# A change to a kernel

A Trainium2 kernel in raw Bass. Each change is traced through the code before it is run; then its result is given, and at the end why.

## The inputs

From the reference program:

~~~python
D_MODEL = 1024
BATCH = 1
SEQ = 512
DEPTH = 2
DEC_BATCH = 8
DEC_SEQ = 1
PAST_LEN = 512
PAGE_SIZE = 128
DEPTH_A = DEPTH // 2
DEPTH_B = DEPTH - DEPTH_A
A_HEAD = 64
A_HEADS = D_MODEL // A_HEAD
LORA_DECAY = 64
LORA_AAA = 64
LORA_MV = 32
LORA_GATE = 160
LNX_EPS = 64e-5
WINDOWS = (128, 512, 2048)
DILATIONS = (1, 4, 16)
N_GROUPS_B = len(WINDOWS)
B_HEAD = 64
B_HEADS_PER_GROUP = D_MODEL // B_HEAD
B_KV_HEADS = 4
B_REP = B_HEADS_PER_GROUP // B_KV_HEADS
QBLOCK = 128
N_BUCKETS = 32
MAX_DISTANCE = 2048
MOE_GROUPS = 4
MOE_EXPERTS_PER_GROUP = 4
MOE_EXPERTS = MOE_GROUPS * MOE_EXPERTS_PER_GROUP
MOE_TOP_K = 2
MOE_HIDDEN = 512
ALPHA = (2.0 * DEPTH) ** 0.25
BETA = (8.0 * DEPTH) ** -0.25
LN_EPS = 1e-5
kernel_name = 'yoco_rwkv7_dilated_hmoe_step'
~~~

The reference program's inputs, by name, type and shape:

~~~text
x_prompt: float32 [1, 512, 1024]
x_sample: float32 [8, 1, 1024]
state_a_wkv: float32 [1, 8, 16, 64, 64]
state_a_shift: float32 [1, 8, 1024]
cache_kv_g0: float32 [8, 128, 2, 4, 64]
cache_kv_g1: float32 [8, 512, 2, 4, 64]
cache_kv_g2: float32 [8, 512, 2, 4, 64]
ln_g: float32 [2, 2, 1024]
ln_b: float32 [2, 2, 1024]
a_mu: float32 [1, 6, 1024]
a_w_rkv: float32 [1, 3, 1024, 1024]
a_w0: float32 [1, 1024]
a_w1: float32 [1, 1024, 64]
a_w2: float32 [1, 64, 1024]
a_a0: float32 [1, 1024]
a_a1: float32 [1, 1024, 64]
a_a2: float32 [1, 64, 1024]
a_v0: float32 [0, 1024]
a_v1: float32 [0, 1024, 32]
a_v2: float32 [0, 32, 1024]
a_g1: float32 [1, 1024, 160]
a_g2: float32 [1, 160, 1024]
a_k_k: float32 [1, 1024]
a_k_a: float32 [1, 1024]
a_r_k: float32 [1, 16, 64]
a_lnx_g: float32 [1, 1024]
a_lnx_b: float32 [1, 1024]
a_w_o: float32 [1, 1024, 1024]
b_w_kv: float32 [1024, 3, 2, 4, 64]
b_w_q: float32 [1, 1024, 3072]
b_w_o: float32 [1, 1024, 1024]
rel_bias: float32 [32, 48]
moe_w_gc: float32 [2, 1024, 4]
moe_b_gc: float32 [2, 4]
moe_w_gf: float32 [2, 1024, 4, 4]
moe_b_gf: float32 [2, 4, 4]
moe_w_gate: float32 [2, 16, 1024, 512]
moe_w_up: float32 [2, 16, 1024, 512]
moe_w_down: float32 [2, 16, 512, 1024]
~~~

## The kernel

This version passes the check below. Parts that the changes do not touch are left out, as marked.

~~~python
import math
from contextlib import ExitStack
import numpy as np
import concourse.bass as bass
from concourse import mybir
F32 = mybir.dt.float32
I32 = mybir.dt.int32
U32 = mybir.dt.uint32
ACT = mybir.ActivationFunctionType
ALU = mybir.AluOpType
AX = mybir.AxisListType.X
D = 1024
SEQ = 512
REQ = 8
ROWS = SEQ + REQ
TILES = 5
KT = D // 128
HALF = ROWS // 2
HEADS = 16
HD = 64
PAIRS = HEADS // 2
CHUNK = 64
CHUNKS = SEQ // CHUNK
EXPERTS = 16
# ... lines 25 to 27 left out
LN_EPS = 1e-5
# ... lines 29 to 32 left out
DECAY = -math.exp(-0.5)
RING = 6
# ... lines 35 to 37 left out
EXTRA = 8
SLOT = 2048
CAP = 96
SUBS = CAP // 32
# ... lines 42 to 45 left out
def tile_rows(t):
    return 128 if t < 4 else REQ
# ... lines 48 to 84 left out
    own = [(0, True)] * 3
# ... lines 86 to 89 left out
def constants():
# ... lines 91 to 93 left out
    c.add("ident", np.eye(128, dtype=np.float32))
# ... lines 95 to 114 left out
    c.add("valid", np.stack([(np.arange(128) < tile_rows(t)) for t in range(TILES)], 1).astype(np.float32))
    e = np.arange(EXPERTS, dtype=np.float32)
# ... lines 117 to 119 left out
    c.add("carry", np.repeat((np.arange(EXPERTS * (TILES + 1)) % (TILES + 1) != 0).astype(np.float32)[None], 128, 0))
    c.add("steps", np.repeat((CAP + SPILL * np.arange(7, dtype=np.float32))[None], 128, 0))
    c.add("spillno", np.repeat(np.repeat(np.arange(SPILLS, dtype=np.float32), EXPERTS)[None], 128, 0))
    return c
class Core:
    def __init__(self, nc, stack, io):
# ... lines 126 to 132 stand in the diff
        self.slots = [self.ring[:, i] for i in range(RING)]
        self.landed = [nc.alloc_semaphore(f"weights_landed{i}") for i in range(RING + EXTRA)]
        self.slot_free = nc.alloc_semaphore("weight_slot_free")
        self.router = self.sb(stack, "router", [128, 2, KT, 32])
        self.router_bias = self.sb(stack, "router_bias", [128, 2, 20])
        self.router_landed = nc.alloc_semaphore("router_landed")
        self.table = self.dram("rows", [ROWS, D])
        self.tokens = self.dram("tokens", [ROWS, D])
        self.tokens_stored = nc.alloc_semaphore("tokens_stored")
        self.lists = self.dram("lists", [PLACES, 1], I32)
        self.ids = self.sb(stack, "ids", [128, TILES], I32)
        self.no_ids = self.sb(stack, "no_ids", [128, PLACES // 128], I32)
        self.expert_out = self.dram("expert_out", [PLACES, D])
# ... lines 146 to 151 left out
    def sem(self, name):
        self.names += 1
        self.phase.append(self.nc.alloc_semaphore(f"{name}_{self.names}"))
        return self.phase[-1]
# ... lines 156 to 159 left out
    def sb(self, stack, name, shape, dt=F32):
        self.names += 1
        return stack.enter_context(self.nc.sbuf_tensor(f"{name}_{self.names}", shape, dt))
# ... lines 163 to 165 left out
    def c(self, name, rows=128):
        at, n = self.layout.at[name]
        return self.const[0:rows, at:at + n]
    def att(self, table, name, rows=128):
# ... lines 170 to 197 left out
class Feed:
    def __init__(self, core, chunks):
        self.core, self.chunks = core, chunks
# ... lines 201 to 210 left out
    def upto(self, sp, used_here, stop, pool=range(RING)):
        core = self.core
        while core.issued < stop and core.held_by[core.oldest(pool)] < core.used_at_block + used_here:
            view, src = self.chunks[core.issued]
            core.load_chunk(sp, view, src, pool)
def time_mix_projections(core, vecs, out, kk, feed, low_dram):
    nc, ps, io = core.nc, core.banks, core.io
    with ExitStack() as own:
# ... lines 219 to 225 left out
        order = ("r", "w", "a", "g", "k", "v")
# ... lines 227 to 233 left out
        pair = lambda job, h: ps[2 * (job % 4) + h]
        upper, lower = slice(0, 64), slice(64, 128)
        S = core.sem
# ... lines 237 to 248 left out
        core.used_at_block = core.used
        with nc.Block() as block:
            @block.sync
            def _(sp):
# ... lines 253 to 269 left out
                for lo in range(SPILL_AT, PLACES, 128):
                    sp.dma_start(core.expert_out[lo:lo + 128, :], core.const[:, 0:D]).then_inc(filled, 16)
# ... lines 272 to 277 left out
            def _(pool):
                pool.memset(core.no_ids[:, :], 0).then_inc(no_ids_made, 1)
                for l in range(2):
                    pool.dma_start(core.router[:, l, :, 0:4], io["moe_w_gc"][l].rearrange("(k p) g -> p k g", p=128)).then_inc(core.router_landed, 16)
                    pool.dma_start(core.router[:, l, :, 4:20], io["moe_w_gf"][l].rearrange("(k p) g e -> p k (g e)", p=128)).then_inc(core.router_landed, 16)
                    pool.dma_start(core.router_bias[:, l, 0:4], io["moe_b_gc"][l:l + 1].to_broadcast([128, 4])).then_inc(core.router_landed, 16)
                    pool.dma_start(core.router_bias[:, l, 4:20], io["moe_b_gf"][l:l + 1].rearrange("o g e -> o (g e)").to_broadcast([128, 16])).then_inc(core.router_landed, 16)
            @block.tensor
            def _(pe):
                ident = core.c("ident")
                pe.wait_ge(ident_in, 16)
                for t in range(TILES):
# ... lines 290 to 294 left out
                    for kt in range(KT):
                        bank = ps[2 * (t % 4) + kt // 4]
# ... lines 297 to 300 left out
                pe.transpose(ps[2][:, 0:104], vrows, ident[0:104, 0:104]).then_inc(vec_turned, 1)
# ... lines 302 to 401 left out
            def _(dve):
                def turn(t):
                    n = tile_rows(t)
                    dve.wait_ge(turned, t + 1)
                    src = ps[2 * (t % 4)][:, :].rearrange("p (q t) -> p q t", q=4)[:, :, 0:n]
# ... lines 407 to 421 left out
                def gain(kt):
# ... lines 423 to 466 left out
            def _(act):
                act.dma_start(vrows[0:48, :], io["a_mu"][0].rearrange("c (k p) -> (c k) p", p=128)).then_inc(vectors_in, 16)
                at = 48
                for name in ("a_w0", "a_a0", "a_k_k", "a_k_a", "a_r_k", "a_lnx_g", "a_lnx_b"):
                    src = io[name][0]
                    src = src.rearrange("(k a) b -> k (a b)", a=2) if name == "a_r_k" else src.rearrange("(k p) -> k p", p=128)
                    act.dma_start(vrows[at:at + 8, :], src).then_inc(vectors_in, 16)
                    at += 8
                for t in range(TILES):
                    n = tile_rows(t)
                    act.wait_ge(turned, t + 1)
                    src = ps[2 * (t % 4) + 1][:, :].rearrange("p (q t) -> p q t", q=4)[:, :, 0:n]
# ... lines 479 to 522 left out
def time_mix_chunks(core, f, kk):
    nc, ps, io = core.nc, core.banks, core.io
    QUADS = PAIRS // 2
    with ExitStack() as own:
# ... lines 527 to 562 left out
        S = core.sem
# ... lines 564 to 575 left out
        rows = (slice(0, 64), slice(64, 128))
        ident = core.c("ident")
# ... lines 578 to 588 left out
        with nc.Block() as block:
# ... lines 590 to 876 left out
            def _(act):
# ... lines 878 to 884 left out
                def copy_t(k, l):
                    act.wait_ge(t_turned, 5 * k + l)
                    src = ps[2][:, :].rearrange("p (q t) -> p q t", q=PAIRS)
# ... lines 888 to 919 left out
                def copy_vector(n):
                    act.wait_ge(vec_turned, n + 1)
                    for h in range(2):
                        act.activation(halves[2 * n + h][0:REQ], ps[5 + h][0:REQ, :], ACT.Exp if names[n][0] == "w" else ACT.Copy,
                                       scale=DECAY if names[n][0] == "w" else 1.0).then_inc(vec_copied, 1)
# ... lines 925 to 1021 left out
def time_mix_gate(core, vecs, f, kk, rows, feed, low_dram):
    nc, ps, io = core.nc, core.banks, core.io
    y, yc, root, r, k, v = f["w"], f["a"], kk, f["r"], f["k"], f["v"]
    with ExitStack() as own:
# ... lines 1026 to 1028 left out
        S = core.sem
        low_in, rows_in = S("gate_weights_landed"), S("rows_landed")
        scaled, product = S("r_scaled"), S("rk_product")
        centred, summed, varied, gated = S("centred"), S("bonus_summed"), S("variance"), S("gate_product")
# ... lines 1033 to 1035 left out
        core.used_at_block = core.used
        with nc.Block() as block:
# ... lines 1038 to 1056 left out
            def _(pe):
                def centre(kt):
# ... lines 1059 to 1104 left out
            def _(act):
                def spread(kt):
                    act.wait_ge(centred, kt + 1)
                    for h in range(2):
                        act.activation(root[:, kt, half(h)], ps[h][:, 0:HALF], ACT.Square, scale=0.125)
                    for h in range(2):
                        ins = act.activation(yc[:, kt, half(h)], ps[h][:, 0:HALF], ACT.Copy)
                    ins.then_inc(squared, 1)
# ... lines 1113 to 1153 left out
def request_products(pe, bank, x, w, at=0):
# ... lines 1155 to 1185 left out
def output_norm(core, own, z, rows, layer, feed, stop, final_rows, x, early_slots, L):
    nc, ps, io = core.nc, core.banks, core.io
    order = (4, 0, 1, 2, 3)
    wr, br = core.router[:, layer], core.router_bias[:, layer]
    gain, shift = core.sb(own, "gain", [128, D]), core.sb(own, "shift", [128, D])
    stats, mv = core.sb(own, "stats", [128, TILES, 4, 6]), core.sb(own, "mv", [128, TILES, 4])
    shift_rows, shift_part, base = core.sb(own, "shift_rows", [KT, 128]), core.sb(own, "shift_part", [128, 20]), core.sb(own, "logit_base", [128, 20])
    spread = core.sb(own, "shift_spread", [128, KT, 20])
    S = core.sem
    mm, added, req, req_added = S("out_product"), S("out_added"), S("request_product"), S("request_added")
    got, st, ag, root = S("norm_weights"), S("norm_stats"), S("norm_aggregated"), S("norm_root")
    scaled, final, turned, kept = S("norm_scaled"), S("norm_final"), S("rows_turned"), S("turned_kept")
# ... lines 1198 to 1203 left out
        core.used_at_block = used_at_block
# ... lines 1205 to 1209 left out
        core.used_at_block = used_at_block + 4
    def tensor(pe):
# ... lines 1212 to 1236 left out
        for t in range(4):
            for q in range(4):
                if t:
                    pe.wait_ge(added, 4 * (t - 1) + q + 1)
                if t == 0 and q == 1:
                    pe.wait_ge(sh, 16)
                    pe.transpose(ps[7][:, 0:KT], shift_rows[:, :], core.c("ident")[0:KT, 0:KT]).then_inc(sh_turned, 1)
# ... lines 1244 to 1262 left out
    def vector(dve):
# ... lines 1264 to 1279 left out
        def scale(i):
# ... lines 1281 to 1284 left out
            dve.bn_aggr(mv[0:n, t, 0:2], stats[0:n, t, 0:parts].rearrange("p a b -> p (a b)")).then_inc(ag, 1)
            dve.wait_ge(ag, 3 * i + 1)
            dve.tensor_scalar(mv[0:n, t, 3:4], mv[0:n, t, 1:2], LN_EPS, None, ALU.add).then_inc(ag, 1)
            dve.wait_ge(ag, 3 * i + 2)
            dve.reciprocal(mv[0:n, t, 3:4], mv[0:n, t, 3:4]).then_inc(ag, 1)
            if i == 0:
                dve.wait_ge(got, 32)
            for h in range(2):
                r = rows[0:n, t, half(h)]
                dve.scalar_tensor_tensor(r, r, mv[0:n, t, 0:1], gain[0:n, half(h)], ALU.subtract, ALU.mult).then_inc(scaled, 1)
        def finish(i, h):
            t = order[i]
            n = tile_rows(t)
            if h == 0:
                dve.wait_ge(root, i + 1)
            dve.wait_ge(turned, 2 * i + h + 1)
            dve.scalar_tensor_tensor(final_rows[0:n, t, half(h)], rows[0:n, t, half(h)], mv[0:n, t, 2:3], shift[0:n, half(h)],
                                     ALU.mult, ALU.add).then_inc(final, 1)
        def logits(i):
# ... lines 1304 to 1306 left out
            dve.scalar_tensor_tensor(L[0:n, t, :], ps[4][0:n, 20 * t:20 * t + 20], mv[0:n, t, 2:3], base[0:n, :], ALU.mult, ALU.add).then_inc(lset, 1)
# ... lines 1308 to 1315 left out
        dve.tensor_reduce(shift_part[:, :], spread[:, :, :].rearrange("p k c -> p c k"), AX, ALU.add).then_inc(sp_made, 1)
# ... lines 1317 to 1336 left out
    def scalar(act):
        def roots(i):
            t = order[i]
            n = tile_rows(t)
            act.wait_ge(ag, 3 * i + 3)
            act.activation(mv[0:n, t, 2:3], mv[0:n, t, 3:4], ACT.Sqrt).then_inc(root, 1)
        def keep(i, h):
# ... lines 1344 to 1346 left out
            src = ps[6 + h][:, :].rearrange("p (q t) -> p q t", q=4)[:, :, 0:n]
            act.activation(x[:, 4 * h:4 * h + 4, t * 128:t * 128 + n], src, ACT.Copy).then_inc(kept, 1)
        act.dma_start(shift_rows[:, :], io["ln_b"][layer, 0, :].rearrange("(k p) -> k p", p=128)).then_inc(sh, 16)
        act.dma_start(gain[:, :], io["ln_g"][layer, 0:1, :].to_broadcast([128, D])).then_inc(got, 16)
        act.dma_start(shift[:, :], io["ln_b"][layer, 0:1, :].to_broadcast([128, D])).then_inc(got, 16)
# ... lines 1352 to 1381 left out
def expert_layer(core, own, v_x, L, ahead, rows, x, layer, stores, feed, stop, next_stop, kv=None):
    nc, ps, io = core.nc, core.banks, core.io
    xe = [core.sb(own, f"xe{i}", [128, D]) for i in range(2)]
    xT = core.sb(own, "xT", [128, KT, CAP])
    sg = core.sb(own, "sg", [128, SUBS, 128])
    hid = core.sb(own, "hid", [128, SUBS, 128])
    hT = core.sb(own, "hT", [128, SUBS, 128])
    yo = [core.sb(own, f"yo{i}", [128, SUBS, 256]) for i in range(2)]
    v_y = core.sb(own, "spill_y", [128, 2, 256])
    plan = {"slots": core.sb(own, "slots", [128, 2, TILES], I32), "weights": core.sb(own, "weights", [128, 2, TILES]),
            "expert": core.sb(own, "expert", [128, SPILLS], I32), "spills": core.sb(own, "spills", [128, 1], I32)}
    every = range(RING + EXTRA)
# ... lines 1394 to 1405 left out
    lists = core.sb(own, "lists", [128, EXPERTS], I32)
    v_list = core.sb(own, "spill_list", [128, 1], I32)
    cnt = core.sb(own, "cnt", [128, 5, 16])
    sf = core.sb(own, "sf", [128, 2, TILES])
    ef = core.sb(own, "ef", [128, SPILLS])
    over = hid[:, :, :].rearrange("p u k -> p (u k)")[:, 0:112].rearrange("p (e k) -> p e k", e=16)
    ge = hT[:, :, :].rearrange("p u k -> p (u k)")[:, 0:16 * SPILLS].rearrange("p (w e) -> p w e", e=16)
# ... lines 1413 to 1418 stand in the diff
    d, ex, rk, scat = core.sem("route_dve"), core.sem("route_exp"), core.sem("ranks"), core.sem("ids_scattered")
    listed, lists_made, lists_landed, ids_made = core.sem("listed"), core.sem("first_lists_made"), core.sem("lists_landed"), core.sem("ids_made")
    xl, xt, xc = [core.sem(f"expert_rows_landed{i}") for i in range(2)], core.sem("x_turned"), core.sem("x_copied")
    gu, sd, gd, hd = core.sem("gate_up"), core.sem("sigmoid"), core.sem("gated"), core.sem("hidden")
    ht, hc = core.sem("hidden_turned"), core.sem("hidden_copied")
    yd, yc, ys = core.sem("down"), core.sem("down_copied"), [core.sem(f"down_stored{i}") for i in range(2)]
    v = {n: core.sem("spill_" + n) for n in ("x_turned", "x_copied", "gate_up", "sigmoid", "gated", "hidden",
                                             "turned", "h_copied", "down", "y_copied", "stored", "slot_free", "list_landed", "x_landed", "passed", "begun")}
    v_landed = [core.sem(f"spill_weights_landed{j}") for j in range(6)]
    got, st, ag, root = core.sem("norm_weights"), core.sem("norm_stats"), core.sem("norm_aggregated"), core.sem("norm_root")
    gat, sums = [[core.sem(f"pair_gathered{t}_{k}") for k in range(2)] for t in range(TILES)], core.sem("combine_sums")
    totals, centre, squares = core.sem("row_sums"), core.sem("row_centre"), core.sem("row_squares")
    scaled, final, out = core.sem("norm_scaled"), core.sem("norm_final"), core.sem("norm_stored")
    turned, kept = core.sem("rows_turned"), core.sem("turned_kept")
    req, req_added, mm, ev = core.sem("kv_request_product"), core.sem("kv_request_added"), core.sem("kv_product"), core.sem("kv_copied")
    k_turned, k_kept = core.sem("k_turned"), core.sem("k_copied")
    steps = {}
    turned_in = (2, 7)
    kv_banks = ((0, 1, 2), (3, 4, 7))
    count = {"n": 0}
# ... lines 1439 to 1444 stand in the diff
    spill_rows = lambda at: core.expert_out[bass.ds(at, SPILL), :].rearrange("(s t) (r c) -> r t s c", t=32, r=4)
    def vector(dve):
        def step(ins, name=None):
            ins.then_inc(d, 1)
# ... lines 1449 to 1452 left out
        def by_tile(a):
            return a.rearrange("p (o e) -> p o e", o=1).to_broadcast([128, TILES, a.shape[1]])
        step(dve.memset(chosen[:, 0, :], 0.0))
        by_group = lambda a: a.rearrange("p (t o) -> p t o", o=1).to_broadcast([128, 5 * TILES, 4])
# ... lines 1457 to 1460 left out
        rank4 = core.c("rank16")[:, 0:4].rearrange("p (o e) -> p o e", o=1).to_broadcast([128, 5 * TILES, 4])
        for k, (src, top, of) in enumerate(((scores, best, first_of), (less, second, second_of))):
            if k:
                step(dve.scalar_tensor_tensor(less, first_of, 3.0 * NEG, scores, ALU.mult, ALU.add))
            step(dve.tensor_reduce(one(top), each(src), AX, ALU.max))
            step(dve.tensor_tensor(each(of), each(src), by_group(top), ALU.is_equal))
# ... lines 1467 to 1469 left out
        step(dve.tensor_tensor(tiles(group), tiles(first_of)[:, :, 0:4], one(core.c("valid")).to_broadcast([128, TILES, 4]), ALU.mult))
        picked = lambda a: a.rearrange("p t (g e) -> p t g e", g=4)
        in_group = tiles(group).rearrange("p t (g o) -> p t g o", o=1).to_broadcast([128, TILES, 4, 4])
        step(dve.tensor_tensor(chosen[:, 1:TILES + 1, :], tiles(first_of)[:, :, 4:20], tiles(second_of)[:, :, 4:20], ALU.add))
        step(dve.tensor_tensor(picked(chosen[:, 1:TILES + 1, :]), picked(chosen[:, 1:TILES + 1, :]), in_group, ALU.mult), "selected")
        step(dve.tensor_tensor(g[:, :, :, 0], L[:, :, 0:4], tiles(best)[:, :, 0:1].to_broadcast([128, TILES, 4]), ALU.subtract), "group_logits")
# ... lines 1476 to 1511 left out
        step(dve.tensor_tensor(one(plan["weights"][:, 1, :]), one(plan["weights"][:, 0, :]), s[:, :, 7:8], ALU.mult))
# ... lines 1513 to 1518 left out
        def take(e):
            if e:
                dve.wait_ge(gu, SUBS * e)
            for h in range(2):
                dve.wait_ge(xt, 2 * e + h + 1)
                dve.tensor_copy(xT[:, 4 * h:4 * h + 4, :], ps[5 + h][:, :].rearrange("p (q t) -> p q t", q=4)[:, :, 0:CAP]).then_inc(xc, 1)
        def gated(e, u):
# ... lines 1526 to 1529 left out
            if e:
                dve.wait_ge(ht, i - SUBS + 1)
            dve.tensor_tensor(hid[:, u], sg[:, u], ps[u][:, 128:256], ALU.mult).then_inc(hd, 1)
        def take_hidden(e):
            dve.wait_ge(ht, SUBS * e + SUBS)
            dve.tensor_copy(hT[:, :, :], ps[7][:, 0:128 * SUBS].rearrange("p (u k) -> p u k", u=SUBS)).then_inc(hc, SUBS)
        take(0)
        for e in range(EXPERTS):
            gated(e, 0)
            gated(e, 1)
            if e + 1 < EXPERTS:
# ... lines 1541 to 1543 left out
            if e == 3:
                dve.wait_ge(core.tokens_stored, 16 * TILES * (layer + 1))
            if 3 <= e < 3 + TILES:
                r = rows[0:tile_rows(e - 3), e - 3, :]
                dve.tensor_scalar(r, r, ALPHA, None, ALU.mult).then_inc(sums, 1)
        dve.memset(eps[:, :], LN_EPS).then_inc(eps_set, 1)
        n = spills(dve)
        with dve.Fori(0, SPILLS) as i:
            with dve.If(i < n):
                dve.wait_ge(v["x_turned"], i + 2)
                for h in range(2):
                    ins = dve.tensor_copy(xT[:, 4 * h:4 * h + 4, 0:SPILL], ps[5 + h][:, :].rearrange("p (q t) -> p q t", q=4)[:, :, 0:SPILL])
# ... lines 1556 to 1564 left out
        def statistics(i):
            t = order[i]
            n = tile_rows(t)
            r = rows[0:n, t, :]
            for k in range(2):
# ... lines 1570 to 1603 stand in the diff
                r = keys_values[1][0:REQ, 512 * h:512 * h + 512]
                dve.tensor_copy(r, ps[kv_banks[1][h]][0:REQ, :]).then_inc(req_added, 1)
                for g in range(1, 4):
                    dve.wait_ge(req_added, 4 * h + g)
                    dve.tensor_tensor(r, r, ps[kv_banks[1][h]][32 * g:32 * g + REQ, :], ALU.add).then_inc(req_added, 1)
        def keep_keys(u, i):
            t = order[i]
            n = tile_rows(t)
            for h in range(2):
                dve.wait_ge(k_turned, 2 * u + h + 1)
                dst = kF[:, :, :, :].rearrange("p g a r -> p (g a) r")[:, 3 * h:3 * h + 3]
                src = ps[5 + h][:, 0:384].rearrange("p (j r) -> p j r", j=3)
                plain = 3 if t == 4 else 2 * (1 - h)
                if plain:
                    ins = dve.tensor_copy(dst[:, 0:plain, t * 128:t * 128 + n], src[:, 0:plain, 0:n])
                if plain < 3:
                    by_class = dst[:, plain:3, 0:SEQ].rearrange("p j (c t i) -> p j t c i", c=4, t=4)[:, :, t]
                    ins = dve.tensor_copy(by_class, src[:, plain:3].rearrange("p j (i c) -> p j c i", c=4))
# ... lines 1622 to 1624 left out
        if kv:
            kF, v0 = kv
            for i in range(TILES):
                statistics(i)
                normalise(i)
            keep_keys(0, 0)
            add_requests()
# ... lines 1632 to 1641 stand in the diff
        gate = io["moe_w_gate"][layer].rearrange("e (k p) n -> e p k n", p=128)
# ... lines 1643 to 1649 stand in the diff
        with sp.Fori(0, SPILLS) as i:
            with sp.If(i < n):
                e = sp.value_load(plan["expert"][0:1, bass.ds(i, 1)], min_val=0, max_val=EXPERTS - 1)
                pick = lambda w: w[bass.ds(e, 1)].rearrange("o p k n -> (o p) k n")
                sp.wait_ge(scat, 16 * 2 * TILES)
# ... lines 1655 to 1664 left out
        for i in range(TILES + 1):
            if i < TILES:
                t = order[i]
                sp.wait_ge(final, i + 1)
                for dst in stores(t):
                    sp.dma_start(dst, rows[0:tile_rows(t), t, :]).then_inc(out, 16)
                    count += 16
            if kv and i == 1:
                feed.upto(sp, 6 * EXPERTS, next_stop + len(QUERY_SLOTS), QUERY_SLOTS)
            if kv and i:
                t = order[i - 1]
                sp.wait_ge(ev if t < 4 else req_added, 3 * (t + 1) if t < 4 else 12)
                for g in range(3):
# ... lines 1678 to 1684 left out
                    sp.dma_start(dst, keys_values[i - 1][0:tile_rows(t), g * 512:(g + 1) * 512]).then_inc(out, 16)
                    count += 16
        sp.wait_ge(out, count)
    def scalar(act):
        act.wait_ge(d, steps["group_logits"])
        act.activation(g[:, :, :, 1], g[:, :, :, 0], ACT.Exp).then_inc(ex, 1)
        act.wait_ge(d, steps["pair_logit"])
        act.activation(s[:, :, 7:8], s[:, :, 5:6], ACT.Exp).then_inc(ex, 1)
        def sigmoid(e):
            for u in range(SUBS):
                i = SUBS * e + u
                act.wait_ge(gu, i + 1)
                if e:
                    act.wait_ge(hd, i - SUBS + 1)
                act.activation(sg[:, u], ps[u][:, 0:128], ACT.Sigmoid).then_inc(sd, 1)
        def results(e):
            if e >= 2:
                act.wait_ge(ys[e % 2], 64 * (e // 2))
            for u in range(SUBS):
                i = SUBS * e + u
                act.wait_ge(yd, i + 1)
# ... lines 1706 to 1721 stand in the diff
        n = spills(act)
        with act.Fori(0, SPILLS) as i:
            with act.If(i < n):
                for u in range(2):
                    act.wait_ge(v["gate_up"], 2 * i + u + 1)
                    act.activation(sg[:, u], ps[u][:, 0:128], ACT.Sigmoid).then_inc(v["sigmoid"], 1)
                act.wait_ge(v["stored"], 64 * i + 64)
                for u in range(2):
                    act.wait_ge(v["down"], 2 * i + u + 1)
                    act.activation(v_y[:, u], ps[3 + u][:, 0:256], ACT.Copy).then_inc(v["y_copied"], 1)
                act.wait_ge(v["y_copied"], 2 * i + 4)
                dst = spill_rows(SPILL_AT + SPILL * i)
                for r in range(4):
                    act.dma_start(dst[r], v_y[32 * r:32 * r + 32, :, :]).then_inc(v["stored"], 16)
        def moments(i):
# ... lines 1737 to 1744 stand in the diff
            act.activation(spare, r, ACT.Square, bias=mv[0:n, t, 1:2], accum_out=mv[0:n, t, 3:4]).then_inc(squares, 1)
            act.wait_ge(squares, i + 1)
            act.activation(mv[0:n, t, 2:3], mv[0:n, t, 3:4], ACT.Sqrt, scale=1.0 / D, bias=eps[0:n, :]).then_inc(root, 1)
# ... lines 1748 to 1757 stand in the diff
            for h in range(2):
                act.wait_ge(turned, 2 * i + h + 1)
                src = ps[5 + h][:, :].rearrange("p (q t) -> p q t", q=4)[:, :, 0:n]
                act.activation(x[:, 4 * h:4 * h + 4, t * 128:t * 128 + n], src, ACT.Copy).then_inc(kept, 1)
# ... lines 1762 to 1767 stand in the diff
            roots(1)
            evacuate(0, 0)
            roots(2)
            evacuate(0, 1)
# ... lines 1772 to 1776 left out
            for f in range(1, 4):
                evacuate(f, 0)
                evacuate(f, 1)
                if f < 3:
# ... lines 1781 to 1787 stand in the diff
        keep_busy(core, pe, ps[0], 4)
        pe.wait_ge(d, steps["selected"])
        pe.matmul(ps[5][:, 0:16 * (TILES + 1)], core.c("ones"), chosen[:, :, :].rearrange("p s e -> p e s"), start=True, stop=True).then_inc(rk, 1)
        pe.matmul(ps[4][:, 0:80], core.c("earlier"), chosen[:, 1:TILES + 1, :].rearrange("p t e -> p (t e)"), start=True, stop=True).then_inc(rk, 1)
# ... lines 1792 to 1798 left out
        def turn_x(e):
            pe.wait_ge(xl[e % 2], 16 * (e // 2) + 16)
            for h in range(2):
                for q in range(4):
                    kt = 4 * h + q
                    ins = pe.transpose(ps[5 + h][:, q * 128:q * 128 + CAP], xe[e % 2][0:CAP, kt * 128:(kt + 1) * 128], core.c("ident")[0:CAP, 0:CAP])
                    if e and kt == 0:
                        ins.then_inc(core.slot_free, 1)
                ins.then_inc(xt, 1)
        def turn_hidden(e, u):
            i = SUBS * e + u
            if e:
                pe.wait_ge(hc, SUBS * e)
            pe.wait_ge(hd, i + 1)
            pe.transpose(ps[7][:, 128 * u:128 * u + 128], hid[:, u], core.c("ident")).then_inc(ht, 1)
        def gate_and_up(e):
            pe.wait_ge(xc, 2 * e + 2)
            if e:
                pe.wait_ge(hd, SUBS * e)
            for kt in range(KT):
                if kt % 2 == 0:
                    w = core.take_chunk(pe)
                for u in range(SUBS):
                    for q in range(4):
                        ins = pe.matmul(ps[u][32 * q:32 * q + 32, 0:256], xT[:, kt, 32 * u:32 * u + 32], gate_up(w, kt % 2, q),
# ... lines 1824 to 1830 left out
        def down(e):
            w = [core.take_chunk(pe).rearrange("p (k n) -> p k n", k=2) for _ in range(2)]
            for u in range(SUBS):
                i = SUBS * e + u
                pe.wait_ge(hc, i + 1)
                if i >= 2:
                    pe.wait_ge(yc, i - 1)
# ... lines 1838 to 1861 left out
        pe.wait_ge(yc, SUBS * EXPERTS)
        pe.wait_ge(d, steps["plan"])
        n = spills(pe)
        with pe.Fori(0, SPILLS) as i:
            with pe.If(i < n):
# ... lines 1867 to 1882 left out
                for u in range(2):
                    pe.wait_ge(v["hidden"], 2 * i + u + 1)
                    pe.transpose(ps[turned_in[u]][:, 0:128], hid[:, u], core.c("ident")).then_inc(v["turned"], 1)
# ... lines 1886 to 1900 left out
        def turn_rows(i):
            t = order[i]
            n = tile_rows(t)
            pe.wait_ge(final, i + 1)
            for kt in range(KT):
                ins = pe.transpose(ps[5 + kt // 4][:, (kt % 4) * 128:(kt % 4) * 128 + n], rows[0:n, t, kt * 128:(kt + 1) * 128],
                                   core.c("ident")[0:n, 0:n])
                if kt % 4 == 3:
                    ins.then_inc(turned, 1)
        def turn_keys(i):
            t = order[i]
            n = tile_rows(t)
            for m in range(6):
                at = m // 2 * 512 + m % 2 * 128
# ... lines 1915 to 1920 stand in the diff
            turn_rows(0)
            w = [as_k(256)(core.take_chunk(pe)) for _ in range(6)]
            for f in range(4):
                i = at_place[f]
# ... lines 1925 to 1963 left out
    def gpsimd(pool):
# ... lines 1965 to 1967 left out
        pool.wait_ge(core.tokens_stored, 16 * TILES * (layer + 1))
# ... lines 1969 to 1979 left out
        pool.dma_start(lists[0:CAP, :], core.lists[0:SPILL_AT, :].rearrange("(r e) o -> r (e o)", e=EXPERTS)).then_inc(lists_landed, 16)
        pool.wait_ge(lists_landed, 16)
        for e in range(2, EXPERTS):
            pool.wait_ge(xt, 2 * (e - 2) + 2)
            gather(e, lists[0:CAP, e:e + 1])
        pool.wait_ge(d, steps["plan"])
# ... lines 1986 to 1995 left out
        for b in range(2):
            pool.wait_ge(ys[b], 64 * (EXPERTS // 2))
        for i in range(TILES):
            t = order[i]
            n = tile_rows(t)
            for k in range(2):
                pool.indirect_dma_start(out=pair[i][0:n, k, :], out_offset=None, in_=core.expert_out,
                                        in_offset=bass.IndirectOffsetOnAxis(ap=plan["slots"][0:n, k, t:t + 1], axis=0)).then_inc(gat[i][k], 16)
    return {"sync": sync, "tensor": tensor, "vector": vector, "scalar": scalar, "gpsimd": gpsimd}
class BiasTables:
    def __init__(self, core, ac, rel):
        self.core, self.ac, self.rel = core, ac, rel
        self.parts = ((0, 384, 4), (384, 544, 1), (544, 704, 1))
        self.vecs = [core.dram(f"bias_copies{g}", [HEADS, 32, hi - lo + shift]) for g, (lo, hi, shift) in enumerate(self.parts)]
        self.stored = core.sem("bias_stored")
# ... lines 2011 to 2022 left out
    def evacuate(self, dve, made, kept):
        dve.wait_ge(made, 1)
        for g, (lo, hi, _) in enumerate(self.parts):
            dve.tensor_copy(self.v[:, lo:hi], self.core.banks[(7, 4, 5)[g]][0:HEADS, 0:hi - lo]).then_inc(kept, 1)
    def store(self, pool, kept):
        pool.wait_ge(kept, 3)
        for g, (lo, hi, _) in enumerate(self.parts):
            src = self.v[:, lo:hi].rearrange("h (o x) -> h o x", o=1).to_broadcast([HEADS, 32, hi - lo])
            pool.dma_start(self.vecs[g][:, :, 0:hi - lo], src).then_inc(self.stored, 16)
# ... lines 2032 to 2042 left out
def decode_and_prompt_attention(core, ac, qF, kF, v0, vcl, rel, bias, z, feed, rows):
    nc, ps, io = core.nc, core.banks, core.io
# ... lines 2045 to 2047 left out
    core.used_at_block = core.used
# ... lines 2049 to 2054 left out
    got, one, made, bias_kept = core.sem("attention_constants_landed"), core.sem("one_row"), core.sem("bias_product"), core.sem("bias_kept")
    classes = core.sem("values_by_class_landed")
    with ExitStack() as own:
# ... lines 2058 to 2070 left out
        mm, ev = core.sem("q_product"), core.sem("q_copied")
        kl, vl = [core.sem(f"keys_landed{g}") for g in range(3)], [core.sem(f"values_landed{g}") for g in range(3)]
        spread, blank, bp, bt = core.sem("rel_spread"), core.sem("masked_q_blank"), core.sem("dec_bias"), core.sem("dec_bias_copied")
        kt, kc, qb, sr = core.sem("keys_turned"), core.sem("keys_copied"), core.sem("masked_q"), core.sem("dec_scores")
        rs, rx, ri, rd, rt, rc = core.sem("dec_softened"), core.sem("dec_exp"), core.sem("dec_inverted"), core.sem("dec_probs"), core.sem("dec_turned"), core.sem("dec_turned_copied")
        ro, r2, rz, rk = core.sem("dec_out"), core.sem("dec_out_copied"), core.sem("dec_picked"), core.sem("dec_kept")
        landed = [core.sem(f"bias_landed{a}") for a in range(2)]
        sc, nr, sf, ex, iv, dv = core.sem("scores"), core.sem("near_added"), core.sem("softened"), core.sem("exps"), core.sem("inverted"), core.sem("probs")
        tu, pc, od, zc, back = core.sem("turned"), core.sem("turned_copied"), core.sem("out_ready"), core.sem("out_kept"), core.sem("rows_back")
        with nc.Block() as block:
            @block.sync
            def _(sp):
                sp.dma_start(ac[1][:, :], io["att_const"]).then_inc(got, 16)
                sp.dma_start(rel[0:32, :, :], io["rel_bias"].rearrange("b (g h) -> b g h", g=3)).then_inc(got, 16)
                for g in range(3):
                    src = caches[g].rearrange("r (k e) s n d -> e k r s (n d)", e=(1, 4, 16)[g])[0, :, :, 0, :]
                    sp.dma_start(keys[g][0:nk[g], :, :], src).then_inc(kl[g], 16)
                feed.upto(sp, 12, KV_END + 3, QUERY_SLOTS)
                sp.wait_ge(bias.stored, 48)
# ... lines 2090 to 2094 left out
                for g in range(2):
                    for c in range(4):
                        src = io[f"kv_g{1 + g}_prompt"][0].rearrange("(i c) s n d -> c i s (n d)", c=4)[c, :, 1, :]
                        sp.dma_start(vcl[:, g, c, :], src).then_inc(classes, 16)
# ... lines 2099 to 2103 left out
                for t in range(TILES):
                    sp.dma_start(rows[0:tile_rows(t), t, :], core.table[t * 128:t * 128 + tile_rows(t), :]).then_inc(back, 16)
                sp.wait_ge(back, 16 * TILES)
            @block.gpsimd
            def _(pool):
                bias.store(pool, bias_kept)
                for g in range(3):
                    src = caches[g].rearrange("r (k e) s n d -> e k r s (n d)", e=(1, 4, 16)[g])[0, :, :, 1, :]
# ... lines 2112 to 2272 left out
            def _(dve):
# ... lines 2274 to 2280 left out
                def mask_queries(g):
                    dve.wait_ge(ev, 8 * g + 8)
                    src = qF[:, :, g, 4 * SEQ:4 * ROWS].rearrange("p a (r c) -> p a r c", r=REQ)
# ... lines 2284 to 2304 left out
                def scale(p):
# ... lines 2306 to 2371 left out
            def _(act):
# ... lines 2373 to 2382 left out
                for job in range(24):
# ... lines 2384 to 2387 left out
                    for h in range(2):
                        src = ps[2 * (job % 3) + h]
# ... lines 2390 to 2402 left out
def attention(core, x, feed, rows, kF, v0):
    with ExitStack() as s1:
# ... lines 2405 to 2409 left out
        bias = BiasTables(core, ac, rel)
# ... lines 2411 to 2418 left out
def program(nc, io):
    with ExitStack() as st:
        core = Core(nc, st, io)
# ... lines 2422 to 2432 left out
        feed = Feed(core, chunks)
# ... lines 2434 to 2446 left out
                rows = core.sb(s2, "rows", [128, TILES, D])
# ... lines 2448 to 2468 left out
        rows = nc.alloc_sbuf_tensor_at("rows_again", [128, TILES, D], F32, offset=nc.sbuf_base)
        with ExitStack() as s1:
# ... lines 2471 to 2475 left out
            every = range(RING + EXTRA)
# ... lines 2477 to 2479 left out
            yp, ys = io["y_prompt"][0], io["y_sample"].rearrange("r o d -> r (o d)")
# ... lines 2481 to 2493 left out
    arrays, io = {}, {}
# ... lines 2495 to 2499 left out
        io[name] = nc.dram_tensor(f"in_{name}", a.shape, mybir.dt.from_np(a.dtype), kind="ExternalInput").ap()
    for name, shape in OUTS:
        io[name] = nc.dram_tensor(f"out_{name}", shape, F32, kind="ExternalOutput").ap()
# ... lines 2503 to 2505 left out
~~~

## The check

Each version is built for the chip and then run in the instruction-level simulator with its race detector on. The run must end, and the outputs must be finite and agree with the reference within bounds. A version can fail by a data race, a semaphore race, a deadlock, NaN or inf, wrong values, a read of memory that it has not written, or a refusal by the build. The simulator fills memory that was never written with NaN and refuses most reads of bytes that still belong to an earlier tile.

## Change 1, to the kernel above

~~~diff
--- before.py
+++ after.py
@@ -126,7 +126,8 @@
         self.nc, self.io, self.stack = nc, io, stack
         self.names = 0
         self.layout = constants()
-        self.banks = [stack.enter_context(nc.psum_tensor(f"bank{i}", [128, 512], F32)) for i in range(8)]
+        self.bank_pairs = [stack.enter_context(nc.psum_tensor(f"banks{i}", [128, 1024], F32)) for i in range(4)]
+        self.banks = [pair[:, 512 * h:512 * h + 512] for pair in self.bank_pairs for h in range(2)]
         self.const = self.sb(stack, "const", [128, self.layout.n])
         self.ring = self.sb(stack, "ring", [128, RING, SLOT])
         self.phase = []
@@ -1413,6 +1414,7 @@
     picks = v_x[:, 0:2 * TILES * CAP].rearrange("p (u t c) -> p u t c", u=2, t=TILES)
     stats, mv = core.sb(own, "stats", [128, TILES, 2, 6]), core.sb(own, "mv", [128, TILES, 4])
     eps, eps_set = core.sb(own, "eps", [128, 1]), core.sem("eps_set")
+    root_of_eps = core.sb(own, "root_of_eps", [128, 1])
     gain, shift = xe
     order = (0, 4, 1, 2, 3) if kv else range(TILES)
     at_place = [order.index(t) for t in range(TILES)]
@@ -1439,6 +1441,9 @@
     spills = lambda engine: engine.value_load(plan["spills"][0:1, 0:1], min_val=0, max_val=SPILLS)
     v_slots = [s for s in feed.oldest_when(next_stop, every, RING + EXTRA, ahead) if not (kv and s in QUERY_SLOTS)][0:6]
     v_ring = [core.slots[s] for s in v_slots]
+    combined, spread_made = core.sem("rows_combined"), core.sem("weights_spread")
+    combined_in = lambda i: core.bank_pairs[i % 4]
+    spread = lambda i, k: (xT[:, :, :].rearrange("p k t -> p (k t)")[:, 0:768] if 2 * i + k < 6 else yo[0][:, :, :].rearrange("p u c -> p (u c)"))[:, (2 * i + k) % 6 * 128:(2 * i + k) % 6 * 128 + 128]
     pair = [v_ring[i].rearrange("p (k d) -> p k d", k=2) for i in range(TILES)]
     keys_values = [v_ring[i - 1 if i else TILES][:, 0:1536] for i in range(TILES)]
     out_rows = lambda e: core.expert_out[0:SPILL_AT, :].rearrange("(s t e) (r c) -> e r t s c", t=32, e=EXPERTS, r=4)[e]
@@ -1570,34 +1575,33 @@
                 dve.wait_ge(gat[i][k], 16)
                 dve.wait_ge(sums, TILES + 2 * i + k)
                 dve.scalar_tensor_tensor(r, pair[i][0:n, k, :], plan["weights"][0:n, k, t:t + 1], r, ALU.mult, ALU.add).then_inc(sums, 1)
-            if not kv:
-                return
             dve.wait_ge(sums, TILES + 2 * i + 2)
             for h in range(2):
                 dve.bn_stats(stats[0:n, t, h, :], rows[0:n, t, h * 512:(h + 1) * 512]).then_inc(st, 1)
             dve.wait_ge(st, 2 * i + 2)
             dve.bn_aggr(mv[0:n, t, 0:2], stats[0:n, t].rearrange("p a b -> p (a b)")).then_inc(ag, 1)
-            dve.wait_ge(ag, 2 * i + 1)
-            dve.tensor_scalar(mv[0:n, t, 3:4], mv[0:n, t, 1:2], LN_EPS, None, ALU.add).then_inc(ag, 1)
             if i == 0:
                 dve.wait_ge(got, 32)
+            dve.wait_ge(ag, 2 * i + 1)
             dve.scalar_tensor_tensor(r, r, mv[0:n, t, 0:1], gain[0:n, :], ALU.subtract, ALU.mult).then_inc(scaled, 1)
         def normalise(i):
             t = order[i]
             n = tile_rows(t)
-            if not kv:
-                r = rows[0:n, t, :]
-                if i == 0:
-                    dve.wait_ge(got, 32)
-                dve.wait_ge(squares, i + 1)
-                dve.scalar_tensor_tensor(r, r, mv[0:n, t, 1:2], gain[0:n, :], ALU.add, ALU.mult).then_inc(scaled, 1)
-                dve.wait_ge(root, i + 1)
-                dve.reciprocal(mv[0:n, t, 2:3], mv[0:n, t, 2:3]).then_inc(ag, 1)
-                dve.wait_ge(ag, i + 1)
-            else:
-                dve.wait_ge(root, 2 * i + 2)
+            dve.wait_ge(root, i + 1)
+            dve.reciprocal(mv[0:n, t, 2:3], mv[0:n, t, 2:3]).then_inc(ag, 1)
+            dve.wait_ge(ag, 2 * i + 2 if kv else i + 1)
             dve.wait_ge(scaled, i + 1)
-            dve.scalar_tensor_tensor(rows[0:n, t, :], rows[0:n, t, :], mv[0:n, t, 2:3], shift[0:n, :], ALU.mult, ALU.add).then_inc(final, 1)
+            src = rows[0:n, t, :] if kv else pair[i][0:n, 1, :]
+            dve.scalar_tensor_tensor(rows[0:n, t, :], src, mv[0:n, t, 2:3], shift[0:n, :], ALU.mult, ALU.add).then_inc(final, 1)
+        def centred(i):
+            t = order[i]
+            n = tile_rows(t)
+            if i == 0:
+                dve.wait_ge(got, 32)
+            dve.wait_ge(combined, i + 1)
+            dve.wait_ge(totals, i + 1)
+            dve.wait_ge(centre, i + 1)
+            dve.scalar_tensor_tensor(pair[i][0:n, 1, :], rows[0:n, t, :], mv[0:n, t, 1:2], gain[0:n, :], ALU.add, ALU.mult).then_inc(scaled, 1)
         def add_requests():
             for h in range(3):
                 dve.wait_ge(req, 2 * h + 2)
@@ -1632,10 +1636,16 @@
             for u, i in ((1, 2), (2, 3), (3, 1), (4, 4)):
                 keep_keys(u, i)
         else:
-            statistics(0)
-            for i in range(1, TILES):
-                statistics(i)
-                normalise(i - 1)
+            dve.wait_ge(ys[0], 64 * (EXPERTS // 2))
+            for i in range(TILES):
+                t = order[i]
+                n = tile_rows(t)
+                for k in range(2):
+                    dve.tensor_scalar(spread(i, k)[0:n, 0:n], core.c("ident")[0:n, 0:n], plan["weights"][0:n, k, t:t + 1], None, ALU.mult).then_inc(spread_made, 1)
+            for i in range(TILES):
+                centred(i)
+                if i:
+                    normalise(i - 1)
             normalise(TILES - 1)
     def sync(sp):
         feed.upto(sp, 0, stop, every)
@@ -1643,7 +1653,14 @@
         up = io["moe_w_up"][layer].rearrange("e (k p) n -> e p k n", p=128)
         down = io["moe_w_down"][layer].rearrange("e (k p) n -> e p k n", p=128)
         half = lambda slot, m: slot[:, 1024 * m:1024 * m + 1024].rearrange("p (k n) -> p k n", k=2)
-        feed.upto(sp, 6 * EXPERTS, next_stop, every)
+        feed.upto(sp, 6 * EXPERTS, next_stop - (4 if kv else 0), every)
+        sp.wait_ge(yc, SUBS * EXPERTS)
+        for r in (2, 3):
+            sp.dma_start(out_rows(EXPERTS - 1)[r], yo[(EXPERTS - 1) % 2][32 * r:32 * r + 32, :, :]).then_inc(ys[(EXPERTS - 1) % 2], 16)
+        if kv:
+            for b in range(2):
+                sp.wait_ge(ys[b], 64 * (EXPERTS // 2))
+            feed.upto(sp, 6 * EXPERTS, next_stop, every)
         sp.wait_ge(core.slot_free, core.held_by[v_slots[-1]] + 1)
         sp.wait_ge(d, steps["plan"])
         n = spills(sp)
@@ -1706,16 +1723,17 @@
                 act.activation(yo[e % 2][:, u], ps[3 + i % 2][:, 0:256], ACT.Copy).then_inc(yc, 1)
             act.wait_ge(yc, SUBS * e + SUBS)
             dst = out_rows(e)
-            for r in range(4):
+            for r in range(4 if e + 1 < EXPERTS else 2):
                 act.dma_start(dst[r], yo[e % 2][32 * r:32 * r + 32, :, :]).then_inc(ys[e % 2], 16)
         for e in range(EXPERTS + 1):
             if e < EXPERTS:
                 sigmoid(e)
+            else:
+                act.wait_ge(xt, 2 * EXPERTS)
+                act.dma_start(gain[:, :], io["ln_g"][layer, 1:2, :].to_broadcast([128, D])).then_inc(got, 16)
+                act.dma_start(shift[:, :], io["ln_b"][layer, 1:2, :].to_broadcast([128, D])).then_inc(got, 16)
             if e:
                 results(e - 1)
-        act.wait_ge(xt, 2 * EXPERTS)
-        act.dma_start(gain[:, :], io["ln_g"][layer, 1:2, :].to_broadcast([128, D])).then_inc(got, 16)
-        act.dma_start(shift[:, :], io["ln_b"][layer, 1:2, :].to_broadcast([128, D])).then_inc(got, 16)
         act.sem_inc(v["y_copied"], 2)
         act.sem_inc(v["stored"], 64)
         act.wait_ge(d, steps["plan"])
@@ -1737,8 +1755,8 @@
             t = order[i]
             n = tile_rows(t)
             r, spare = rows[0:n, t, :], pair[i][0:n, 0, :]
-            act.wait_ge(sums, TILES + 2 * i + 2)
-            act.activation(spare, r, ACT.Copy, accum_out=mv[0:n, t, 0:1]).then_inc(totals, 1)
+            act.wait_ge(combined, i + 1)
+            act.activation(r, combined_in(i)[0:n, :], ACT.Copy, accum_out=mv[0:n, t, 0:1]).then_inc(totals, 1)
             act.wait_ge(totals, i + 1)
             act.activation(mv[0:n, t, 1:2], mv[0:n, t, 0:1], ACT.Copy, scale=-1.0 / D).then_inc(centre, 1)
             act.wait_ge(centre, i + 1)
@@ -1748,10 +1766,8 @@
         def roots(i):
             t = order[i]
             n = tile_rows(t)
-            act.wait_ge(ag, 2 * i + 2)
-            act.activation(mv[0:n, t, 2:3], mv[0:n, t, 3:4], ACT.Ln).then_inc(root, 1)
-            act.wait_ge(root, 2 * i + 1)
-            act.activation(mv[0:n, t, 2:3], mv[0:n, t, 2:3], ACT.Exp, scale=-0.5).then_inc(root, 1)
+            act.wait_ge(ag, 2 * i + 1)
+            act.activation(mv[0:n, t, 2:3], mv[0:n, t, 1:2], ACT.Sqrt, bias=eps[0:n, :]).then_inc(root, 1)
         def keep(i):
             t = order[i]
             n = tile_rows(t)
@@ -1762,6 +1778,8 @@
         def evacuate(f, b):
             act.wait_ge(mm, 3 * f + b + 1)
             act.activation(keys_values[at_place[f]][:, 512 * b:512 * b + 512], ps[kv_banks[f == 2][b]][:, :], ACT.Copy).then_inc(ev, 1)
+        act.wait_ge(eps_set, 1)
+        act.activation(root_of_eps[:, :], eps[:, :], ACT.Sqrt)
         if kv:
             roots(0)
             keep(0)
@@ -1781,7 +1799,6 @@
                     keep(f + 2)
                 evacuate(f, 2)
         else:
-            act.wait_ge(eps_set, 1)
             for i in range(TILES):
                 moments(i)
     def tensor(pe):
@@ -1915,6 +1932,30 @@
                 ins = pe.transpose(ps[5 + m // 3][:, m % 3 * 128:m % 3 * 128 + n], keys_values[i][0:n, at:at + 128], core.c("ident")[0:n, 0:n])
                 if m % 3 == 2:
                     ins.then_inc(k_turned, 1)
+        def add_residual(i):
+            t = order[i]
+            n = tile_rows(t)
+            pe.wait_ge(sums, t + 1)
+            if i >= 4:
+                pe.wait_ge(totals, i - 3)
+            for h in range(2):
+                pe.matmul(combined_in(i)[0:n, 512 * h:512 * h + 512], core.c("ident")[0:n, 0:n], rows[0:n, t, 512 * h:512 * h + 512], start=True, stop=False)
+        def add_pair(i):
+            t = order[i]
+            n = tile_rows(t)
+            pe.wait_ge(spread_made, 2 * i + 2)
+            for k in range(2):
+                pe.wait_ge(gat[i][k], 16)
+                for h in range(2):
+                    ins = pe.matmul(combined_in(i)[0:n, 512 * h:512 * h + 512], spread(i, k)[0:n, 0:n], pair[i][0:n, k, 512 * h:512 * h + 512], start=False, stop=k == 1)
+            ins.then_inc(combined, 1)
+        if not kv:
+            add_residual(0)
+            add_residual(1)
+            for i in range(TILES):
+                add_pair(i)
+                if i + 2 < TILES:
+                    add_residual(i + 2)
         if kv:
             pe.wait_ge(gat[0][1], 16)
             keep_busy(core, pe, ps[0], 5)
~~~

### Trace

1. The diff, hunk by hunk.
- `Core`: eight one-bank PSUM tensors become four `[128, 1024]` tensors; `banks` become 512-column slices.
- `expert_layer` names: `root_of_eps` [128, 1]; semaphores `combined` and `spread_made`; `combined_in(i)` = bank pair i % 4; `spread(i, k)` = 128 columns of `xT` or `yo[0]`.
- `vector`: for kv, one reciprocal replaces the epsilon add and Ln/Exp. For non-kv, `statistics` is replaced by diagonal weight matrices, `centred` and `normalise`.
- `sync`: the feed is split for kv, and half of expert 15's store moves to SP (`ys[1]`).
- `scalar`: the gain/shift loads move earlier, `moments` reads PSUM, `roots` uses Sqrt, and the `eps_set` wait moves up.
- `tensor`: `add_residual` and `add_pair` for non-kv.

2. PSUM shape. A pair is 1024 x 4 = 4096 bytes, two 2 KiB banks, and four pairs fill 16 KiB. `banks[2i+h]` is columns 512h..512h+511, so each matmul stays in one bank. The ACT read of 1024 columns crosses two banks of the same partitions; the Trainium skill (Advanced Engine Details) allows one instruction to read several banks. `ps[2][:, 0:104]` slices a slice, as `half(slot, m)` already does with `slots`.

3. Spread matrices. `xT` holds 8 x 96 = 768 columns and `yo[0]` holds 3 x 256 = 768. Indices 0..5 are in `xT`; 6..9 are columns 0..511 of `yo[0]`. Each is written `[0:n, 0:n]` and read the same way, so no unwritten byte is used. lhsT is diagonal, giving weight times row.
Could PE still read `xT`? The last `gate_and_up` ends with gu = 48; sigmoid waits on it, and DVE multiplies after the sigmoid, before this code. A spill orders itself similarly through gate_up and sigmoid, though its DVE lines are partly left out.
Could a store still read `yo[0]`? Eight even experts at 64 give 512, and `dve.wait_ge(ys[0], 64 * (EXPERTS // 2))` is 512. Closed.

4. Residual and pair sums, non-kv, order 0..4. DVE scales tile t at e = 3 + t, making `sums` t + 1; PE waits for t + 1. The first matmul of each half has `start=True`, and four later ones over two halves have `start=False`, so each bank takes identity, k = 0, k = 1 in sequence. The two halves are different banks, so one start does not clear the other's bits. For tile 4, n = 8 and every matmul of the group names the same eight partitions.
`spread_made` reaches 2i + 2 after both matrices of tile i. i = 0 waits 2; i = 2 waits 6; i = 4 waits 10, the total.
Bank reuse: `add_residual(4)` reuses pair 0 and waits `totals` 1, the completed ACT copy of tile 0. It is issued after `add_pair(2)`, and ACT's copy of tile 0 needs only `combined` 1. No cycle.

5. Moments and centring. `combined` i + 1 is on the last matmul. ACT then writes rows (PE's read of them is done), accumulates into mv 0, and scales into mv 1. Square writes `pair[i][:, 0]` after PE read it; `centred` writes `pair[i][:, 1]` after waiting `combined`, `totals` and `centre`. Does dropping the `squares` wait let rows be overwritten under Square? `centred` no longer writes rows; `normalise` does, after root i + 1, which follows squares. `centred` itself reads rows on DVE before that. `scaled` i + 1 orders the read of pair half 1. Closed.
`ag` for non-kv is i + 1, as `statistics` is not called. DVE runs centred(0), centred(1), normalise(0), and so on to normalise(4); none needs a later one.

6. kv statistics. Tile i makes `ag` 2i + 1 by bn_aggr, then 2i + 2 by the reciprocal. `roots(i)` waits 2i + 1 and computes sqrt(var + eps) into mv 2; the reciprocal is in place after root i + 1, and the final multiply waits 2i + 2. Values agree with the old exp(-0.5 ln). `eps` is memset before the spill loop, and ACT waits `eps_set` first. `root_of_eps` is written and not read. The remaining `roots` calls of kv are partly left out; their order was not changed.

7. Store of expert 15. ACT sends r = 0, 1 and SP r = 2, 3 after yc 48, all adding to `ys[1]`: 7 x 64 + 32 + 32 = 512. ACT's last earlier wait, at e = 15, is 64 x 7 = 448, met before yc 48 and hence before SP's increments. No mixed count meets 448, and 512 needs all. Does SP block on itself? The weights of experts 0..15 are issued by the first `upto`; the later chunks wait on PE uses in this layer. For kv, the `ys` waits precede the last four chunks, which the later projections use, and the stores need nothing from SP beyond the two just issued. No cycle.

8. Gain and shift. `gain, shift = xe`; ACT waits xt 32, so the turns up to turn_x(15) have read both buffers. That turn must precede sigmoid(15), already past. `got` 32 is both loads.

9. Earlier users of the PSUM banks in non-kv. Without spills, hd 48 frees ps[0..2], yc 48 frees ps[3] and ps[4], hc and xc free 7, 5 and 6. With spills, ACT reads `ps[3 + u]` for `v_y`, and PE now writes ps[2] and ps[3] in `add_residual(1)` with only a `sums` wait. Is the last spill's read of ps[3] ordered before it? The printed lines show `v["y_copied"]` incremented by ACT, preloaded by 2, and the PE side of that handshake is in lines left out (1886 to 1900). Banks 4 and up are written after `add_pair(0)`, which waits for gathers behind gpsimd's end. For ps[3], order exists if those lines wait for the current copy, or if this layer has no spill at run time: tokens average 2 x 520 / 16 = 65 per expert against CAP 96. Neither is printed, so this stays a possible bank conflict, not a finding.

10. New operands. The fp32 matmul moves 512 columns, at the limit. The pointer scalar and identity are SBUF. Growth of SBUF is one [128, 1] tensor. gpsimd's gather gating is untouched, and PE waits 16 on each `gat[i][k]`.

11. Weighing. Counts, values and reuse all close on printed lines. The riskiest new access is PE's write of pair 1 in `add_residual(1)`, closed by `pe.wait_ge(yc, SUBS * EXPERTS)` when no spill runs and open to unseen lines when one does. The forecast is a pass, with a data race on ps[3] as the main alternative.

Verdict before the run: it passes the check (chance of passing: 68 in 100).

### Result

The version passed the check. It also gave the right result on a Trainium2 chip.

## Why change 1 passed

A near version failed with a data race:

~~~text
PsumBankConflict: PSUM bank conflict (core 0): Activation READ(banks0) and the earlier DVE READ(banks0) both use PSUM bank 0, partitions 0-31, and nothing orders them: the earlier instruction is DVE instruction #1547 and engine Activation is only synchronized with DVE instructions through #1538.
[cut]
~~~

From that version to this one:

~~~diff
--- before.py
+++ after.py
@@ -1592,5 +1592,6 @@
             dve.wait_ge(ag, 2 * i + 2 if kv else i + 1)
             dve.wait_ge(scaled, i + 1)
-            dve.scalar_tensor_tensor(rows[0:n, t, :], rows[0:n, t, :], mv[0:n, t, 2:3], shift[0:n, :], ALU.mult, ALU.add).then_inc(final, 1)
+            src = rows[0:n, t, :] if kv else pair[i][0:n, 1, :]
+            dve.scalar_tensor_tensor(rows[0:n, t, :], src, mv[0:n, t, 2:3], shift[0:n, :], ALU.mult, ALU.add).then_inc(final, 1)
         def centred(i):
             t = order[i]
@@ -1599,6 +1600,7 @@
                 dve.wait_ge(got, 32)
             dve.wait_ge(combined, i + 1)
+            dve.wait_ge(totals, i + 1)
             dve.wait_ge(centre, i + 1)
-            dve.scalar_tensor_tensor(rows[0:n, t, :], combined_in(i)[0:n, :], mv[0:n, t, 1:2], gain[0:n, :], ALU.add, ALU.mult).then_inc(scaled, 1)
+            dve.scalar_tensor_tensor(pair[i][0:n, 1, :], rows[0:n, t, :], mv[0:n, t, 1:2], gain[0:n, :], ALU.add, ALU.mult).then_inc(scaled, 1)
         def add_requests():
             for h in range(3):
@@ -1753,7 +1755,7 @@
             t = order[i]
             n = tile_rows(t)
-            r, spare = combined_in(i)[0:n, :], pair[i][0:n, 0, :]
+            r, spare = rows[0:n, t, :], pair[i][0:n, 0, :]
             act.wait_ge(combined, i + 1)
-            act.activation(spare, r, ACT.Copy, accum_out=mv[0:n, t, 0:1]).then_inc(totals, 1)
+            act.activation(r, combined_in(i)[0:n, :], ACT.Copy, accum_out=mv[0:n, t, 0:1]).then_inc(totals, 1)
             act.wait_ge(totals, i + 1)
             act.activation(mv[0:n, t, 1:2], mv[0:n, t, 0:1], ACT.Copy, scale=-1.0 / D).then_inc(centre, 1)
@@ -1936,6 +1938,5 @@
             pe.wait_ge(sums, t + 1)
             if i >= 4:
-                pe.wait_ge(scaled, i - 3)
-                pe.wait_ge(squares, i - 3)
+                pe.wait_ge(totals, i - 3)
             for h in range(2):
                 pe.matmul(combined_in(i)[0:n, 512 * h:512 * h + 512], core.c("ident")[0:n, 0:n], rows[0:n, t, 512 * h:512 * h + 512], start=True, stop=False)
~~~

The easiest break is two engines on the PSUM pair that holds a tile's sum. Here one instruction reads it: `act.activation(r, combined_in(i)[0:n, :], ACT.Copy, ...)` puts the sum in `rows`. Square and `centred` then read SBUF, `centred` after `dve.wait_ge(totals, i + 1)`, and writes `pair[i][0:n, 1, :]`, while Square writes half 0. PE rewrites pair 0 for i = 4 after `pe.wait_ge(totals, i - 3)`, which is `totals` 1, the only read done.

In the near version `r` was `combined_in(i)`, so Copy and Square both read the pair, and `centred` read it as well. Square and `centred` both waited for `centre` i + 1 (`centred` also for `combined`) and neither for the other, so nothing ordered the two. The message reports an Activation read and an earlier DVE read of bank 0; likely tile 0's Square and `centred(0)`, though tile 4 also uses pair 0 and the message does not name the tile. Waiting for `scaled` and `squares` before reuse held PE back but left the two readers unordered.

The message's rule, that two engines must not use one bank and quadrant unordered even for two reads, agrees with the Trainium skill's PSUM page. The chip result is given for this version only; none is given for the near version.

The trace in hindsight. The forecast was right. Steps 4 and 5 decided it: one ACT copy empties each pair, and reuse waits for `totals`. The trace never asked whether ACT and DVE could read one bank together, so that risk closed without being named.

Step 7 is false in "the weights of experts 0..15 are issued by the first `upto`": 16 experts take 6 chunks each, 96, the pool has 14 slots, and the first call passes 0 uses, so most come from the second call, with `6 * EXPERTS`. That call still precedes the SP wait, and the conclusion stands.

Step 9 rested on left-out lines; the pass shows no ps[3] conflict in the checked run, but not whether a spill ran.

To carry over. When a sum moves into PSUM and several engines need it, list every reader of each bank, reads against reads included, and check that a wait orders each pair or that one reader copies it to SBUF first.
